# A change to a kernel

A Trainium2 kernel in raw Bass. Each change is traced through the code before it is run; then its result is given, and at the end why.

## The inputs

From the reference program:

~~~python
D_MODEL = 1024
BATCH = 1
SEQ = 256
DEPTH = 1
NSA_HEADS = 8
NSA_KV_GROUPS = 2
NSA_HEADS_PER_GROUP = NSA_HEADS // NSA_KV_GROUPS
NSA_HEAD_DIM = 64
CMP_BLOCK = 32
CMP_STRIDE = 16
CMP_RATIO = CMP_BLOCK // CMP_STRIDE
CMP_HIDDEN = 256
SLC_BLOCK = 64
SLC_TOPK = 16
WINDOW = 512
Q_BLOCK = 128
GLA_HEADS = 4
GLA_KEY_DIM = 64
GLA_VAL_DIM = 128
GLA_RANK = 16
GLA_TAU = 16.0
GLA_CHUNK = 64
MOE_GROUPS = 4
MOE_EXPERTS_PER_GROUP = 8
MOE_N_EXPERTS = MOE_GROUPS * MOE_EXPERTS_PER_GROUP
MOE_TOPK = 2
MOE_D_FF = 512
ROPE_THETA = 10000.0
EPS = 1e-6
NEG_INF = -1e30
FORCED_SCORE = 1e4
NSA_Q_W = NSA_HEADS * NSA_HEAD_DIM
NSA_KV_W = NSA_KV_GROUPS * NSA_HEAD_DIM
GLA_QK_W = GLA_HEADS * GLA_KEY_DIM
GLA_V_W = GLA_HEADS * GLA_VAL_DIM
IN_SPLITS = (NSA_Q_W,) + (NSA_KV_W,) * 6 + (3 * NSA_HEADS, GLA_QK_W, GLA_QK_W, GLA_V_W, GLA_RANK, GLA_V_W, D_MODEL, D_MODEL)
IN_WIDTH = sum(IN_SPLITS)
DEPTH_2 = 2
GRID_W = 64
CTX_LEN = 256
NORM_EPS = 1e-6
HEAD_DIM = 64
A_HEADS = 8
def setup_inputs(seed=0):
    out = dict(first_inputs(seed))
    for name, value in second_inputs(seed + 1).items():
        if name != "x":
            out[name + "_2"] = value
    return out
def setup_inputs(seed=0):
    import zlib
    import numpy as np
    out = dict(_drawn_inputs(seed))
    spreads = {}
    factors = {'cmp_pos_k': 8.0,
     'cmp_b1_k': 8.0,
     'cmp_b2_k': 8.0,
     'cmp_pos_v': 3.959,
     'cmp_b1_v': 8.0,
     'cmp_b2_v': 5.321,
     'gla_norm_g': 3.635,
     'b_grp': 3.368,
     'b_exp': 6.514,
     'g_final': 2.736,
     'ada_b_2': 7.038,
     'norm_g_2': 8.0,
     'a_sink_2': 8.0,
     'b_q_norm_g_2': 8.0,
     'b_w_uq_2': 4.258,
     'b_kv_norm_g_2': 8.0,
     'c_rpb_2': 8.0}
    for name, (base, spread) in spreads.items():
        noise = np.random.default_rng([zlib.crc32(name.encode()), seed]).standard_normal(out[name].shape)
        drawn = base * np.exp(spread * noise) if base else spread * noise
        out[name] = __import__('jax').numpy.asarray(drawn.astype(out[name].dtype))
    for name, factor in factors.items():
        out[name] = (out[name] * factor).astype(out[name].dtype)
    return out
~~~

## The kernel

This version passes the check below. Parts that the changes do not touch are left out, as marked.

~~~python
from collections import namedtuple
from contextlib import ExitStack
import numpy as np
import concourse.bass as bass
from concourse import mybir
from concourse.alu_op_type import AluOpType as ALU
F32 = mybir.dt.float32
F32R = mybir.dt.float32r
I32 = mybir.dt.int32
U32 = mybir.dt.uint32
ACT = mybir.ActivationFunctionType
X = mybir.AxisListType.X
# ... lines 13 to 15 left out
GROUP = 4
CAP = 128 // GROUP
# ... lines 18 to 23 left out
CONST = [("ident", 128), ("nhalf", 16), ("inv", 32), ("desc", 8), ("iota", 64), ("pick", 2), ("minus", 1), ("sel", 120), ("bd", 8), ("fold", 30), ("causal", 256),
# ... lines 25 to 34 left out
def bc(ap, axis, n):
    a = ap.unsqueeze(axis)
    shape = list(a.shape)
    shape[axis] = n
    return a.to_broadcast(shape)
class Banks:
    def __init__(self, ps, full, evac):
        self.ps, self.full, self.evac = ps, full, evac
# ... lines 43 to 71 left out
        self.e, self.sem, self.n = e, sem, 0
# ... lines 73 to 100 left out
class Weights:
# ... lines 102 to 108 left out
    def take(self, name):
        ring = self.fours if name[0] in "GUD" else self.context if self.context and name.startswith("ctx/") else self.ring
        key, src, i = (self.side, name), self.source[name.split("/")[-1]], ring.next()
        self.n[i] += 16
        self.tiles[key] = Tile(shaped(self.views[i], src.shape), src, self.sems[i], self.n[i], i)
        self.order.append(key)
        under = self.over.get(i, (i,))
        self.ahead_of[key] = list(dict.fromkeys(self.last[x] for x in under if x in self.last))
        self.fresh[key] = [x for x in under if x not in self.last]
        for x in under:
            self.last[x] = key
# ... lines 120 to 136 left out
def build(nc, d, out):
    with ExitStack() as ctx:
        sems = {}
        def sem(name):
            if name not in sems:
                sems[name] = ctx.enter_context(nc.semaphore(name))
            return sems[name]
        def sb(name, shape, dt=F32):
            return ctx.enter_context(nc.sbuf_tensor(name, shape, dt))
        ps = [ctx.enter_context(nc.psum_tensor(f"ps{i}", [128, 512], F32)) for i in range(8)]
        bank = Banks(ps, [sem(f"full{i}") for i in range(8)], [sem(f"evac{i}") for i in range(8)])
# ... lines 148 to 212 left out
        places_ = m("places", [128, 2, 32, CAP])
# ... lines 214 to 246 left out
        key = m("key", [128, 2, 32])
        cnt = m("cnt", [128, 1])
        flag = m("flag", [1, 1], I32)
# ... lines 250 to 279 left out
        def C(name):
            a, n = const_o[name]
            return cst[:, a:a + n]
# ... lines 283 to 285 left out
        ident = C("ident")
        nhalf = C("nhalf")
# ... lines 288 to 391 left out
        def rest_splits(e, who, sp, name, more=0):
            upto = min(sp.names.index(name) + 1 + more, len(sp.names))
            for j in range(sp.at.get(who, 0), upto):
                if sp.on_pool[j] == (who == "pool"):
                    w = W[sp.names[j]]
                    e.wait_ge(sp.whole, j + 1)
                    e.tensor_tensor(sp.b(j), w.v, sp.a(j).bitcast(F32), ALU.subtract).then_inc(sp.parts[j % NAB], 1)
# ... lines 399 to 404 left out
        def pe_lin_steps(e, sp, name, A, B, cols, tiles, on_pool=(), ring_=None):
            use_ = {i: bank.take(ring_ or ALL, name) for i in tiles}
            for c in range(4):
# ... lines 408 to 410 left out
                for i in tiles:
# ... lines 412 to 414 left out
                    for k in range(2):
                        x = 2 * c + k
                        ins = three(e, t.ps[:, 0:cols], (A[:, x, ts], B[:, x, ts]), (a[:, k, 0:cols], b[:, k, 0:cols]), x == 0, x == 7)
# ... lines 418 to 430 left out
        def pe_linT_steps(e, sp, name, A, B, on_pool=()):
            use_ = [bank.take(ALL, name) for _ in range(4)]
            for c in range(4):
# ... lines 434 to 436 left out
                for x in range(4):
# ... lines 438 to 440 left out
                    for k in range(2):
                        n = 2 * c + k
                        ins = three(e, t.ps[:, 0:256], (a[:, k, cs], b[:, k, cs]), (A[:, n, :], B[:, n, :]), n == 0, n == 7)
# ... lines 444 to 491 left out
        def act_norm(e, name, n, i, A, shifted):
            for k0 in (0, 4):
# ... lines 494 to 499 left out
                e.activation(A[:, k0:k0 + 4, i * 128:(i + 1) * 128], bT[:, (c - 1) % 3, :].rearrange("p (k t) -> p k t", k=4),
                             ACT.Copy).then_inc(upper, 1)
        def norm_part(e, c, i, A, B):
# ... lines 503 to 505 left out
            e.tensor_tensor(B[o], bT[:, (c - 1) % 3, :].rearrange("p (k t) -> p k t", k=4), A[o].bitcast(F32),
                            ALU.subtract).then_inc(lower, 1)
        def pool_norm(e, i, A, B):
            for _ in range(2):
                norm_part(e, norm_pool.up(), i, A, B)
# ... lines 511 to 567 left out
        def dve_attend(e, at, steps, bias_ready=None):
            for step in range(at.n + 4):
                yield
                i = step - 1 + at.soon
                if 0 <= i < at.n:
# ... lines 573 to 580 left out
                    elif u["mode"] == "biased":
# ... lines 582 to 586 left out
                        steps.did(e.tensor_reduce(m[:, 4:5], t.ps[:, 256:512], X, ALU.max))
                        steps.after()
                    else:
                        steps.did(e.tensor_reduce(m[:, 0:1], t.ps[:, 0:nk], X, ALU.max))
# ... lines 591 to 641 left out
        def pool_attend(e, at, steps):
            for step in range(at.n + 4):
# ... lines 644 to 646 left out
                if 0 <= i < at.n:
# ... lines 648 to 652 left out
                    ins = e.tensor_tensor(m[:, 4:5], m[:, 2:3], C("minus"), ALU.pow)
# ... lines 654 to 690 left out
        def pe_pairs(e, at, need=(), idle=0):
# ... lines 692 to 694 left out
            for step in range(at.n + 2):
                if step < at.n:
# ... lines 697 to 701 left out
                    if not at.halves:
                        order.sort(key=lambda o: o[1])
# ... lines 704 to 736 left out
        def dve_pairs(e, at, ready=None):
            for step in range(at.n + 3):
                p = step - 3
                if p >= 0:
                    t, z = bank[at.tag + "_o"][p], at.pairs[p]["z"]
                    e.wait_ge(t.full, t.n)
                    chain(e.tensor_tensor(z, t.ps[:, 128:256], z, ALU.mult))
# ... lines 744 to 749 left out
                if step < at.n:
# ... lines 751 to 753 left out
                    for hp in range(2):
# ... lines 755 to 762 left out
                        else:
                            e.tensor_reduce(m[:, hp:hp + 1], t.ps[:, :], X, ALU.min).then_inc(pair_top, 1)
# ... lines 765 to 794 left out
        def pool_pairs(e, at, before_=None):
            for step in range(at.n):
# ... lines 797 to 809 left out
                e.tensor_tensor(m[:, 4:6], m[:, 2:4], C("minus").to_broadcast([128, 2]), ALU.pow).then_inc(pair_rec, 1)
# ... lines 811 to 815 left out
        def out_lower(e, zT, c, n, done):
            e.wait_ge(o_upper, n)
            e.tensor_tensor(UB[:, 2 * c:2 * c + 2, :], zT[:, 2 * c:2 * c + 2, :], UA[:, 2 * c:2 * c + 2, :].bitcast(F32), ALU.subtract).then_inc(done, 1)
# ... lines 819 to 862 left out
        def dve_modulations(e):
            for l in range(2):
                for c in range(6):
# ... lines 866 to 871 left out
                    e.tensor_reduce(o, t.ps[:, :].rearrange("p (j g x) -> p j x g", j=4, g=4)[:, :, 0:2, :], X, ALU.add).then_inc(t.evac, 1)
# ... lines 873 to 888 left out
        def pool_decayed(e):
            for l, m in enumerate(STEPS):
                for j in range(2):
# ... lines 892 to 896 left out
                    e.tensor_tensor(half_of(E[:, j, :], m, 1), v[:, :, 1, :], mid, ALU.subtract)
                    ins = e.tensor_tensor(half_of(E[:, j, :], m, 0), mid, v[:, :, 0, :], ALU.subtract)
# ... lines 899 to 970 left out
        def dve_decayed(e):
# ... lines 972 to 997 left out
            for i in range(2):
# ... lines 999 to 1007 left out
                V_.did(e.tensor_reduce(ss[:, 4 * i:4 * i + 4], E[:, :, :].rearrange("p a b -> p (a b)").rearrange("p (h e) -> p h e", h=4), X, ALU.add))
# ... lines 1009 to 1080 left out
        def dve_nsa(e):
            def masked(p):
                i, m = NSA_PAIRS[p][1], st[:, p % 4, :]
                n = 128 * (i + 1)
                for hp in range(2):
# ... lines 1086 to 1089 left out
                    for kind in range(2):
                        o = slice(kind * n, kind * n + n)
                        ins = e.tensor_tensor_reduce(bS[:, hp, o], t.ps[:, o], C("causal")[:, 256 - n:], 1.0, 3e38, ALU.add, ALU.min,
# ... lines 1093 to 1133 left out
        def pool_nsa(e):
            def roots(p):
# ... lines 1136 to 1138 left out
                G_.did(e.tensor_tensor(m[:, 0:4], m[:, 4:8], C("minus").to_broadcast([128, 4]), ALU.pow))
# ... lines 1140 to 1143 left out
        def window_pairs():
            for i in range(2):
                for j in range(4):
                    ts, g = slice(i * 128, (i + 1) * 128), j // 2
                    yield {"q": [qaT[half(hp), j, ts] for hp in range(2)],
                           "k": [(0, 256, [kaTx[half(hp), g, :] for hp in range(2)]), (256, 256, [kaTc[half(hp), hp, g, :] for hp in range(2)])],
                           "mask": [C("amask")[:, i * 512:(i + 1) * 512]] * 2, "sink": S("sink")[:, 2 * j:2 * j + 2],
# ... lines 1151 to 1200 left out
        def pe_first(e):
# ... lines 1202 to 1276 left out
            for m in range(2):
                for c in range(2):
                    o = (2 * m + c) * 30
                    ins = e.matmul(t.ps[:, o:o + 30], hsum[:, m * 256 + c * 128:m * 256 + (c + 1) * 128], C("fold"), start=True, stop=True)
# ... lines 1281 to 1300 left out
            e.matmul(t.ps[0:120, 0:128], C("sel")[0:15, :], vc[0:15, :, :].rearrange("p g d -> p (g d)"), start=True, stop=True).then_inc(t.full, 1)
# ... lines 1302 to 1370 left out
        def act_upper(e, name, i, A, n0):
            for k0 in (0, 4):
                t = bank[name][n0 + k0 // 4]
                e.wait_ge(t.full, t.n)
                e.activation(A[:, k0:k0 + 4, i * 128:(i + 1) * 128], blocks(t), ACT.Copy).then_inc(upper_out, 1)
        upper_out = sem("upper_out")
        n_upper = Count()
        def dve_lower(e, name, i, A, B, n0):
            for k0 in (0, 4):
# ... lines 1380 to 1382 left out
                e.tensor_tensor(B[o], blocks(t), A[o].bitcast(F32), ALU.subtract).then_inc(t.evac, 1)
# ... lines 1384 to 1472 left out
        def rope_half(e, dst1, dst2, x1, x2, co, si, tmps, done=None):
# ... lines 1474 to 1480 left out
            e.tensor_tensor(dst1, a, b, ALU.subtract)
# ... lines 1482 to 1493 left out
        def chain(ins):
            V_.did(ins)
            V_.after()
        def dve_first(e):
# ... lines 1498 to 1518 left out
            chain(e.tensor_copy(posf[:, :], post[:, :]))
            chain(e.tensor_tensor(ang[:, :, :], bc(C("inv"), 1, 3), bc(posf[:, :], 2, 32), ALU.mult))
# ... lines 1521 to 1525 left out
            chain(e.tensor_scalar(rr[:, :, :], ang[:, :, :], 1.0 / twopi, magic, ALU.mult, ALU.add))
            chain(e.tensor_scalar(rr[:, :, :], rr[:, :, :], -magic, None, ALU.add))
            for c in (hi, mid, lo):
                chain(e.scalar_tensor_tensor(out=ang[:, :, :], in0=rr[:, :, :], scalar=-c, in1=ang[:, :, :], op0=ALU.mult, op1=ALU.add))
# ... lines 1530 to 1537 left out
            chain(e.tensor_tensor(rr[:, :, :], rr[:, :, :], rr[:, :, :], ALU.mult))
            chain(e.tensor_scalar(cos[:, :, :], rr[:, :, :], -2.0, 1.0, ALU.mult, ALU.add))
# ... lines 1540 to 1569 left out
            chain(e.scalar_tensor_tensor(out=la[:, :, :], in0=la[:, :, :], scalar=0.0, in1=tmp[:, :, :], op0=ALU.min, op1=ALU.subtract))
            chain(e.tensor_scalar(la[:, :, :], la[:, :, :], 1.0 / 16.0, None, ALU.mult))
# ... lines 1572 to 1618 left out
            e.tensor_tensor(vcd.rearrange("p (g h d) -> p g h d", g=2, h=4), bc(t.ps[0:120, 0:128].rearrange("p (g d) -> p g d", g=2), 2, 4),
                            bc(C("bd")[0:120, :].rearrange("p (g h) -> p g h", g=2), 3, 64), ALU.mult).then_inc(t.evac, 1)
            pc = [rt[:, i, 0:120].rearrange("p (h n) -> p h n", h=8) for i in range(2)]
            for i in range(2):
                t = bank["cmp_s"][i]
                e.wait_ge(t.full, t.n)
                e.tensor_tensor(pc[i], t.ps[:, 0:120].rearrange("p (h n) -> p h n", h=8), bc(C("cmpadd")[:, 15 * i:15 * i + 15], 1, 8),
                                ALU.add).then_inc(t.evac, 1)
                e.wait_ge(t.evac, t.n)
                chain(e.tensor_reduce(st[:, i, :], pc[i], X, ALU.min))
                e.tensor_tensor(pc[i], pc[i], bc(st[:, i, :], 2, 15), ALU.subtract).then_inc(c_top, 1)
            for i in range(2):
                e.wait_ge(c_exp, i + 1)
                e.tensor_reduce(st[:, 2 + i, :], pc[i], X, ALU.add).then_inc(c_sum, 1)
                e.wait_ge(c_sum, i + 1)
                chain(e.tensor_tensor(pc[i], pc[i], bc(C("cmpok")[:, 15 * i:15 * i + 15], 1, 8), ALU.mult))
# ... lines 1635 to 1678 left out
        def pool_first(e):
# ... lines 1680 to 1702 left out
            for i in range(2):
                e.wait_ge(c_sum, i + 1)
                G_.did(e.tensor_tensor(st[:, 2 + i, :], st[:, 2 + i, :], C("minus").to_broadcast([128, 8]), ALU.pow))
# ... lines 1706 to 2055 left out
                        e.wait_ge(cadded, 2 * c + i)
                    e.tensor_tensor(scratch, t.ps[:, :], growc[:, c * 512:c * 512 + 512], ALU.mult).then_inc(t.evac, 1)
                    e.wait_ge(t.evac, t.n)
                    e.tensor_tensor(o, o, scratch, ALU.add).then_inc(cadded, 1)
                yield
            yield
            e.wait_ge(crooted, 2)
            for i in range(2):
                e.tensor_scalar(diagc(i), ident, frs[:, i:i + 1], None, ALU.mult).then_inc(cdiag, 1)
            yield
            if gathered:
                e.wait_ge(*gathered)
            for i in range(2):
                dve_plain_norm(e, "cnorm2", i, i, Uc2, Amod[:, 1, 1, :], mod[:, 1, 0:8, 1])
            yield
            yield from quiet(3)
            t = bank["ctx/c5"][1]
            e.wait_ge(t.full, t.n)
            e.tensor_copy(vcc[:, 1, 512:1024], t.ps[:, :]).then_inc(t.evac, 1)
            yield
            yield from quiet(4)
        def pool_context(e):
            yield from quiet(4)
            e.wait_ge(csquared, 1)
            G_.did(e.tensor_scalar(fss[:, 0:4], fss[:, 0:4], EPS, None, ALU.add))
            G_.after()
            e.tensor_tensor(frs[:, 0:4], fss[:, 0:4], nhalf[:, 0:4], ALU.pow).then_inc(crooted, 1)
            e.wait_ge(crooted, 1)
            for hp in range(2):
                if hp == 1:
                    e.wait_ge(cka_zero, 1)
                e.memset(kaTc[64 - 64 * hp:128 - 64 * hp, hp, :, :], 0.0).then_inc(cka_zero, 1)
            e.wait_ge(cka_zero, 2)
            yield
            yield from quiet(12 + 4 + 8 + 8)
            yield from pool_attend(e, CWIN, G_)
            yield from pool_attend(e, CLAT, G_)
            yield from quiet(10)
            e.wait_ge(csquared, 2)
            G_.did(e.tensor_scalar(fss[:, 0:2], fss[:, 0:2], EPS, None, ALU.add))
            G_.after()
            e.tensor_tensor(frs[:, 0:2], fss[:, 0:2], nhalf[:, 0:2], ALU.pow).then_inc(crooted, 1)
            yield
            yield
            yield
            yield from quiet(8)
        class Pace:
            def __init__(self, steps):
                self.steps = steps
                self.work, self.at = 0, 0
            def go(self):
                self.at += 1
                n = 0
                while self.work < ctx_target(self.at):
                    w = next(self.steps, self)
                    if w is self:
                        break
                    self.work += w
                    n += 1
                paces.append(n)
            def follow(self):
                some(self.steps, paces[self.at])
                self.at += 1
            def rest(self):
                while next(self.steps, self) is not self:
                    pass
        def some(steps, n):
            for _ in range(n):
                next(steps)
        paces = []
        wr = S("wr").rearrange("p (k n) -> p k n", k=8)
        lg = bT[:, 2, 256:328].rearrange("p (i n) -> p i n", i=2)
        R = bT[:, 2, 0:256].rearrange("p (i n) -> p i n", i=2)
        A = bT[:, 2, 328:392].rearrange("p (i n) -> p i n", i=2)
        ve = vT[:, :, :].rearrange("p k t -> p (k t)").rearrange("p (a k j) -> p a k j", a=2, k=8)
        gwt = bP[:, 0, :].rearrange("p (a i e j) -> p a i e j", a=2, i=2, e=GROUP)
        sw = bP[:, 1, :].rearrange("p (a t) -> p a t", a=2)
        sl, hp_, hT = bS[:, 0, :], (bS[:, 1, :], bP[:, 2, :]), bT[:, 0:2, :]
        yk = grow
        GROUPS = 32 // GROUP
# ... lines 2136 to 2144 stand in the diff
            for i in range(2):
                t = bank.take(MOE, "router")
                free(e, t)
# ... lines 2148 to 2154 stand in the diff
            mm(e, t.ps[:, 0:32], [(C("before"), A[:, 0, :])])
            mm(e, t.ps[:, 32:64], [(C("ones"), A[:, 0, :]), (C("before"), A[:, 1, :])])
            mm(e, t.ps[:, 64:96], [(C("ones"), A[:, 0, :]), (C("ones"), A[:, 1, :])]).then_inc(t.full, 1)
            some(steps, 1)
            for b in range(4, 8):
                e.wait_ge(bank.evac[b], bank.n[b])
        def act_route(e, steps):
            for c in range(2):
                for i in range(2):
                    e.wait_ge(*emptied(f"out{c}", i))
            act_squares(e, [h[:, 0, :], h[:, 1, :]], 0)
            e.wait_ge(rooted, 3)
            e.activation(turned_rows(0), h[:, 0, :].rearrange("p (d k) -> p k d", k=8), ACT.Copy, scale=rs[:, 0:1]).then_inc(scaled_h, 1)
            for top, done, x in ((grp_top, grp_exp, R[:, :, 1:5]), (e2_top, e2_exp, R[:, :, 50:51])):
                e.wait_ge(top, 1)
                e.activation(x, x, ACT.Exp).then_inc(done, 1)
            some(steps, 4)
        def pool_route(e):
            pool_rsqrt(e, 0, 2, (squared, 3))
        def dve_route(e, steps):
            for i in range(2):
                for k0 in (0, 4):
                    t = bank["vT"][2 * i + k0 // 4]
                    e.wait_ge(t.full, t.n)
                    e.tensor_tensor(vT[:, k0:k0 + 4, i * 128:(i + 1) * 128], blocks(t), bc(S("gffn")[:, k0:k0 + 4], 2, 128),
                                    ALU.mult).then_inc(t.evac, 1)
            e.wait_ge(rooted, 3)
            e.tensor_scalar(turned_rows(1), h[:, 1, :].rearrange("p (d k) -> p k d", k=8), rs[:, 1:2], None, ALU.mult).then_inc(scaled_h, 1)
            for i, t in enumerate(bank["router"]):
                e.wait_ge(t.full, t.n)
                e.scalar_tensor_tensor(out=lg[:, i, :], in0=t.ps[:, 0:36], scalar=rs[:, i:i + 1], in1=S("brout"),
                                       op0=ALU.mult, op1=ALU.add).then_inc(t.evac, 1)
            for t in bank["router"]:
                e.wait_ge(t.evac, t.n)
            g4, e32 = lg[:, :, 0:4], lg[:, :, 4:36].rearrange("p i (g e) -> p i g e", g=4)
            m1, eg, sg, oh4 = R[:, :, 0:1], R[:, :, 1:5], R[:, :, 5:6], R[:, :, 6:10]
            in8, oh8, oh8b, t8 = R[:, :, 16:24], R[:, :, 24:32], R[:, :, 32:40], R[:, :, 40:48]
            ma, mb, e2, dn, c1, c2 = (R[:, :, 48 + n:49 + n] for n in range(6))
            tb_ = R[:, :, 64:96]
            def first_max(oh, x, top, n):
                chain(e.tensor_tensor(oh, x, top.to_broadcast([128, 2, n]), ALU.is_equal))
                chain(e.tensor_tensor(oh, oh, bc(C("desc")[:, 8 - n:8], 1, 2), ALU.mult))
                chain(e.tensor_reduce(dn[:, :, 0], oh, X, ALU.max))
# ... lines 2198 to 2205 stand in the diff
                chain(e.tensor_tensor(groups[:, i], e32[:, i], bc(oh4[:, i], 2, 8), ALU.mult))
                chain(e.tensor_reduce(in8[:, i], groups[:, i].rearrange("p g e -> p e g"), X, ALU.add))
            chain(e.tensor_reduce(ma[:, :, 0], in8, X, ALU.max))
            first_max(oh8, in8, ma, 8)
# ... lines 2210 to 2220 stand in the diff
            chain(e.reciprocal(c1, dn))
            chain(e.tensor_tensor(c2, c1, e2, ALU.mult))
            chain(e.tensor_tensor(oh8, oh8, c1.to_broadcast([128, 2, 8]), ALU.mult))
            chain(e.tensor_tensor(oh8b, oh8b, c2.to_broadcast([128, 2, 8]), ALU.mult))
            chain(e.tensor_tensor(oh8, oh8, oh8b, ALU.add))
# ... lines 2226 to 2243 stand in the diff
                return CTX_NORM2 * (at - CTX_FROM) / (CTX_LAST - CTX_FROM)
            return CTX_NORM2 + (CTX_WORK - CTX_NORM2) * (at - CTX_LAST) / (CTX_POINTS - CTX_LAST)
        def pe_sparse(e, steps):
            pace = Pace(steps)
            def gather(p):
                for k0 in (0, 4):
                    t = sbank.take(MOE, "gather")
                    free(e, t)
                    e.wait_ge(placed, p * GROUP // 8 + 1)
                    e.wait_ge(scaled_h, 2)
                    for k in range(4):
                        ins = mm(e, t.ps[:, k * 128:(k + 1) * 128],
                                 [(xs[:, i, (k0 + k) * 128:(k0 + k + 1) * 128],
                                   places_[:, i, GROUP * p:GROUP * p + GROUP, :].rearrange("p e j -> p (e j)")) for i in range(2)])
                    ins.then_inc(t.full, 1)
            def up(p, n):
                t = sbank.take(MOE, n)
                free(e, t)
                for c in range(4):
                    name = f"{n.upper()}{p}.{c}"
                    if n == "g" and c % 2 == 0:
                        x = sbank["gather"][2 * p + c // 2]
                        e.wait_ge(x.evac, x.n)
                    w = W[name]
                    e.wait_ge(w.full, w.n)
                    for k in range(2):
                        for a in range(GROUP):
                            o = slice(CAP * a, CAP * a + CAP)
                            ins = e.matmul(t.ps[o, :], ve[:, p % 2, 2 * c + k, o], w.v[:, 2 * a + k, :], start=c + k == 0, stop=c + k == 4)
                    if c < 3:
                        ins.then_inc(up_used, 1)
                        W.release(name, up_used, 6 * p + 3 * (n == "u") + c + 1)
                    else:
                        ins.then_inc(t.full, 1)
                        W.release(name, t.full, t.n)
                    pace.go()
            def put_back(p):
                for x in sbank["weights"][p:p + 1] + sbank["y"][2 * p:2 * p + 2]:
                    e.wait_ge(x.evac, x.n)
                if p == GROUPS - 1:
                    for b in range(4):
                        e.wait_ge(bank.evac[b], bank.n[b])
                    for x in sbank["put"][-4:]:
                        e.wait_ge(x.evac, x.n)
                for i in range(2):
                    for c in range(2):
                        if p < GROUPS - 1:
                            t = sbank.take(MOE, "put")
                            free(e, t)
                            to, done = t.ps, t.full
                        else:
                            to, done = ps[2 * i + c], summed
                        e.matmul(to[:, :], sw[:, p % 2, i * 128:(i + 1) * 128], yk[:, p % 2, c * 512:c * 512 + 512],
                                 start=True, stop=True).then_inc(done, 1)
            def weights(p):
                t = sbank.take(MOE, "weights")
                free(e, t)
                e.wait_ge(weighed, p + 1)
                for i in range(2):
                    ins = e.transpose(t.ps[:, i * 128:(i + 1) * 128], gwt[:, p % 2, i].rearrange("p e j -> p (e j)"), ident)
                ins.then_inc(t.full, 1)
            def down(p):
                x = sbank["turn"][p]
                e.wait_ge(x.evac, x.n)
                use_ = [sbank.take(MOE, "y") for _ in range(2)]
                for f in range(4):
                    w = W[f"D{p}.{f}"]
                    e.wait_ge(w.full, w.n)
                    for c, t in enumerate(use_):
                        if f == 0:
                            free(e, t)
                        for a in range(GROUP):
                            o = slice(CAP * a, CAP * a + CAP)
                            ins = e.matmul(t.ps[o, :], hT[:, p % 2, f * 128 + CAP * a:f * 128 + CAP * a + CAP],
                                           w.v[:, a, c * 512:c * 512 + 512], start=f == 0, stop=f == 3)
                        if f == 3:
                            ins.then_inc(t.full, 1)
                    if f < 3:
                        ins.then_inc(down_used, 1)
                        W.release(f"D{p}.{f}", down_used, 3 * p + f + 1)
                    else:
                        W.release(f"D{p}.{f}", t.full, t.n)
                    pace.go()
            def turn(p):
                t, x = sbank.take(MOE, "turn"), sbank["u"][p]
                free(e, t)
                e.wait_ge(x.evac, x.n)
                for f in range(4):
                    ins = e.transpose(t.ps[:, f * 128:(f + 1) * 128], hp_[p % 2][:, f * 128:(f + 1) * 128], ident)
                ins.then_inc(t.full, 1)
            gather(0)
            for p in range(GROUPS):
                up(p, "g")
                if p > 0:
                    put_back(p - 1)
                up(p, "u")
                weights(p)
                if p < GROUPS - 1:
                    gather(p + 1)
                turn(p)
                down(p)
            pace.rest()
            put_back(GROUPS - 1)
        def act_sparse(e, steps):
            pace = Pace(steps)
            for p in range(GROUPS):
                for _ in range(4):
                    pace.follow()
                t = sbank["g"][p]
                e.wait_ge(t.full, t.n)
                if p > 0:
                    x = sbank["u"][p - 1]
                    e.wait_ge(x.evac, x.n)
                e.activation(sl, t.ps[:, :], ACT.Silu).then_inc(t.evac, 1)
                for _ in range(4):
                    pace.follow()
                t = sbank["turn"][p]
                e.wait_ge(t.full, t.n)
                if p >= 2:
                    x = sbank["y"][2 * (p - 2) + 1]
                    e.wait_ge(x.full, x.n)
                e.activation(hT[:, p % 2, :], t.ps[:, :], ACT.Copy).then_inc(t.evac, 1)
                for _ in range(4):
                    pace.follow()
                for c in range(2):
                    t = sbank["y"][2 * p + c]
                    e.wait_ge(t.full, t.n)
                    if p >= 2:
                        x = sbank["put"][4 * (p - 2) + 3]
                        e.wait_ge(x.full, x.n)
                    e.activation(yk[:, p % 2, c * 512:c * 512 + 512], t.ps[:, :], ACT.Copy).then_inc(t.evac, 1)
            pace.rest()
        def dve_sparse(e, steps):
            pace = Pace(steps)
            def gathered(p):
                for k0 in (0, 4):
                    t = sbank["gather"][2 * p + k0 // 4]
                    e.wait_ge(t.full, t.n)
                    if p >= 2:
                        x = sbank["u"][p - 2]
                        e.wait_ge(x.full, x.n)
                    e.tensor_tensor(ve[:, p % 2, k0:k0 + 4, :], t.ps[:, :].rearrange("p (k j) -> p k j", k=4),
                                    bc(S("gffn")[:, k0:k0 + 4], 2, 128), ALU.mult).then_inc(t.evac, 1)
            def added(p):
                for i in range(2):
                    for c in range(2):
                        n = 4 * p + 2 * i + c
                        t, o = sbank["put"][n], h[:, i, c * 512:c * 512 + 512]
                        e.wait_ge(t.full, t.n)
                        if p > 0:
# ... lines 2394 to 2405 stand in the diff
                if p > 0:
                    added(p - 1)
                for _ in range(4):
                    pace.follow()
                t, g = sbank["u"][p], sbank["g"][p]
                e.wait_ge(t.full, t.n)
                e.wait_ge(g.evac, g.n)
                if p >= 2:
                    x = sbank["turn"][p - 2]
                    e.wait_ge(x.full, x.n)
                e.tensor_tensor(hp_[p % 2], t.ps[:, :], sl, ALU.mult).then_inc(t.evac, 1)
                t = sbank["weights"][p]
                e.wait_ge(t.full, t.n)
                if p >= 2:
                    x = sbank["put"][4 * (p - 2) + 3]
                    e.wait_ge(x.full, x.n)
                e.tensor_copy(sw[:, p % 2, :], t.ps[:, 0:256]).then_inc(t.evac, 1)
                if p < GROUPS - 1:
                    gathered(p + 1)
                for _ in range(4):
                    pace.follow()
            pace.rest()
        def pool_sparse(e, steps):
            pace = Pace(steps)
            e.wait_ge(routing, COMBINED)
            for p in range(GROUPS):
                e.wait_ge(placed, p * GROUP // 8 + 1)
                if p >= 2:
                    x = sbank["weights"][p - 2]
                    e.wait_ge(x.full, x.n)
                e.tensor_tensor(gwt[:, p % 2], places_[:, :, GROUP * p:GROUP * p + GROUP, :],
                                bc(comb[:, :, GROUP * p:GROUP * p + GROUP], 3, CAP), ALU.mult).then_inc(weighed, 1)
                for _ in range(12):
                    pace.follow()
            pace.rest()
        dbank = Banks(ps, [None] * 4 + [sem(f"moe_full{i}") for i in range(4)], [None] * 4 + [sem(f"moe_evac{i}") for i in range(4)])
        DENSE = Ring(4, 5, 6, 7)
        d_silu, d_h, d_down = sem("many_silu"), sem("many_h"), sem("many_down")
        combT = bP[0:32, 0, 0:256]
        cb = bP[:, 1, :].rearrange("p (a t) -> p a t", a=2)
        dsl = bP[:, 2, :].rearrange("p (a t) -> p a t", a=2)
        dhT = places_[:, :, :, :].rearrange("p i e j -> p (i e j)").rearrange("p (a f t) -> p a f t", a=2, f=4)
        def pe_dense(e, steps):
            def up(x):
                t = dbank.take(DENSE, "cb")
                free(e, t)
                if x == 0:
                    g = dbank["combT"][0]
                    e.wait_ge(g.evac, g.n)
                e.matmul(t.ps[:, 0:256], ident[0:32, x:x + 1].to_broadcast([32, 128]), combT, start=True, stop=True).then_inc(t.full, 1)
                for c in range(4):
                    for n in "gu":
                        W[f"{n}{x}.{c}"]
                for f in range(4):
                    t = dbank.take(DENSE, "f")
                    free(e, t)
                    for n, o in (("g", 0), ("u", 256)):
                        for k in range(8):
                            w = W[f"{n}{x}.{k // 2}"]
                            if f == 0 and k % 2 == 0:
                                e.wait_ge(w.full, w.n)
                            ins = e.matmul(t.ps[:, o:o + 256], w.v[:, k % 2, f * 128:(f + 1) * 128], vT[:, k, :], start=k == 0, stop=k == 7)
                    ins.then_inc(t.full, 1)
                for c in range(4):
                    for n in "gu":
                        W.release(f"{n}{x}.{c}", t.full, t.n)
            def down(x):
                e.wait_ge(d_h, 4 * x + 4)
                for f in range(4):
                    w = W[f"d{x}.{f}"]
                    e.wait_ge(w.full, w.n)
                for i in range(2):
                    for c in range(2):
                        ins = mm(e, ps[2 * i + c][:, :], [(dhT[:, x % 2, f, i * 128:(i + 1) * 128], W[f"d{x}.{f}"].v[:, 0, c * 512:c * 512 + 512])
                                                          for f in range(4)], start=x == 0, stop=x == 31)
                        if x == 31:
                            ins.then_inc(summed, 1)
                if x < 31:
                    ins.then_inc(d_down, 1)
                for f in range(4):
# ... lines 2486 to 2503 left out
            e.wait_ge(routing, COMBINED)
# ... lines 2505 to 2604 left out
        def rope_pairs(e, x1, x2, i, ca, sa_, n, r, done=None):
            co = bc(C(ca).rearrange("p (i r) -> p i r", i=4)[:, i, :], 1, n)
            si = bc(C(sa_).rearrange("p (i r) -> p i r", i=4)[:, i, :], 1, n)
            rope_half(e, x1, x2, x1, x2, co, si, [rt[:, x, 0:n * r].rearrange("p (h r) -> p h r", h=n) for x in range(4)], done)
        def pe_second(e):
            ALL.at = 4
            later = pe_later(e)
            some(later, 2)
            e.wait_ge(moe_done, 4)
            pe_rows_to_T(e, "norm1", 1)
            some(later, 2)
            e.wait_ge(lower, 7)
            first = pe_lin_steps(e, S2, "qa", UA, UB, 512, range(2), (1, 3))
            some(first, 2)
# ... lines 2619 to 2660 left out
            some(later, 2)
            pe_rows_to_T(e, "norm2", 2)
            some(later, 2)
            e.wait_ge(lower, 11)
            first = pe_linT_steps(e, S2, "c0", UA, UB)
            some(first, 2)
# ... lines 2667 to 2786 left out
        def dve_mean_squares(e, cols, n, c0):
            for i in range(2):
                chain(e.tensor_tensor_reduce(room[:, 0:n], cols(i), cols(i), 1.0, 0.0, ALU.mult, ALU.add, ss[:, c0 + i:c0 + i + 1]))
            e.tensor_scalar(ss[:, c0:c0 + 2], ss[:, c0:c0 + 2], 1.0 / n, EPS, ALU.mult, ALU.add).then_inc(low_sum2, 1)
        def dve_second(e):
# ... lines 2792 to 2802 left out
            chain(e.tensor_tensor_reduce(room2, scaled_rows[1], scaled_rows[1], 1.0, 0.0, ALU.mult, ALU.add, ss[:, 5:6]))
            chain(e.tensor_scalar(ss[:, 6:8], ss[:, 0:2], EPS, EPS, ALU.add, ALU.mult))
# ... lines 2805 to 2843 left out
            chain(e.tensor_copy(krp[:, :, :], cq[:, :, 384:416]))
# ... lines 2845 to 2873 left out
            chain(e.tensor_scalar(nsink[:, :], S("sink"), -1.0, None, ALU.mult))
# ... lines 2875 to 2922 left out
        def pool_second(e):
# ... lines 2924 to 2947 left out
            def bias(p):
# ... lines 2949 to 2954 left out
                e.tensor_tensor(Bm[:, 2 * i:2 * i + 2, 0:256].rearrange("p h (r k) -> p h r k", k=64), bc(bc(C("colmask"), 1, 4), 1, 2),
                                w.v[:, :, 256 * i:256 * i + 256].rearrange("p h (r k) -> p h r k", k=64), ALU.subtract).then_inc(bias_set, 1)
# ... lines 2957 to 3024 left out
        def experts(e, few, many, planned=False):
            e.wait_ge(routing, FLAGGED)
            v = e.value_load(flag[:, :])
            c = counts()
            with e.If(v < CAP + 1):
# ... lines 3030 to 3102 left out
def constants():
# ... lines 3104 to 3135 left out
    o["iota"] = np.tile(np.arange(1, 65), (128, 1))
# ... lines 3137 to 3232 left out
~~~

## The check

Each version is built for the chip and then run in the instruction-level simulator with its race detector on. The run must end, and the outputs must be finite and agree with the reference within bounds. A version can fail by a data race, a semaphore race, a deadlock, NaN or inf, wrong values, a read of memory that it has not written, or a refusal by the build. The simulator fills memory that was never written with NaN and refuses most reads of bytes that still belong to an earlier tile. The race detector takes semaphore waits and drains, with what follows from them, as order. Queue order serves between TensorE's matmuls and transposes, except in the row-tile case below; on another engine it does not order a compute instruction's write after an earlier compute instruction's read, whatever the distance. It also counts as data races, when nothing orders them, two engines on one PSUM bank and 32-partition quadrant, reads included; two matmuls from different row tiles of one tiling mode into one bank and quadrant; and two Pool instructions in which different Q7 cores both read or both write the same 16 partitions, the cores being counted from each operand's start partition. A wait on an engine's compute instruction covers its earlier compute instructions. Most reads of SBUF or PSUM bytes last written under another tensor's name are refused, padding included.

## Change 1, to the kernel above

~~~diff
--- before.py
+++ after.py
@@ -2136,9 +2136,15 @@
         scaled_h = sem("scaled_h")
         grp_top, grp_exp, e2_top, e2_exp = (sem(n) for n in ("grp_top", "grp_exp", "e2_top", "e2_exp"))
         routing, summed, moe_done = (sem(n) for n in ("routing", "summed", "moe_done"))
-        ONEHOT, COMBINED, KEYED, FLAGGED = 1, 2, 3, 4
+        ONEHOT, KEYED, FLAGGED, COMBINED = 1, 2, 3, 4
         def turned_rows(i):
             return xs[:, i, :].rearrange("p (k d) -> p k d", k=8)
+        placed = sem("placed")
+        def place_eight(e, x):
+            e.wait_ge(routing, KEYED)
+            for i in range(2):
+                ins = e.tensor_tensor(places_[:, i, x:x + 8, :], bc(C("iota")[:, 0:CAP], 1, 8), bc(key[:, i, x:x + 8], 2, CAP), ALU.is_equal)
+            ins.then_inc(placed, 1)
         def pe_route(e, steps):
             for i in range(2):
                 pe_to_T(e, "vT", lambda k: h[:, i, :].rearrange("p (d k) -> p k d", k=8)[:, k, :], 8, MOE, emptied("out0", i), emptied("out1", i))
@@ -2148,7 +2154,7 @@
                 e.wait_ge(*emptied("vT", 2 * i))
                 e.wait_ge(*emptied("vT", 2 * i + 1))
                 mm(e, t.ps[:, 0:36], [(vT[:, k, i * 128:(i + 1) * 128], wr[:, k, :]) for k in range(8)]).then_inc(t.full, 1)
-            some(steps, 3)
+            some(steps, 2)
             t = bank.take(MOE, "count")
             free(e, t)
             e.wait_ge(routing, ONEHOT)
@@ -2198,8 +2204,6 @@
                 chain(e.tensor_tensor(oh, oh, dn.to_broadcast([128, 2, n]), ALU.is_equal))
             chain(e.tensor_reduce(m1[:, :, 0], g4, X, ALU.max))
             e.tensor_tensor(eg, g4, m1.to_broadcast([128, 2, 4]), ALU.subtract).then_inc(grp_top, 1)
-            e.wait_ge(grp_exp, 1)
-            chain(e.tensor_reduce(sg[:, :, 0], eg, X, ALU.add))
             first_max(oh4, g4, m1, 4)
             groups = tb_.rearrange("p i (g e) -> p i g e", g=4)
             for i in range(2):
@@ -2210,11 +2214,22 @@
             chain(e.scalar_tensor_tensor(out=t8, in0=oh8, scalar=NEG, in1=in8, op0=ALU.mult, op1=ALU.add))
             chain(e.tensor_reduce(mb[:, :, 0], t8, X, ALU.max))
             first_max(oh8b, t8, mb, 8)
-            e.tensor_tensor(e2, mb, ma, ALU.subtract).then_inc(e2_top, 1)
             chain(e.tensor_tensor(t8, oh8, oh8b, ALU.add))
             av = A.rearrange("p i (g e) -> p i g e", g=4)
             e.tensor_tensor(av[:, 0], bc(t8[:, 0], 1, 4), bc(oh4[:, 0], 2, 8), ALU.mult)
             e.tensor_tensor(av[:, 1], bc(t8[:, 1], 1, 4), bc(oh4[:, 1], 2, 8), ALU.mult).then_inc(routing, 1)
+            e.tensor_tensor(e2, mb, ma, ALU.subtract).then_inc(e2_top, 1)
+            t = bank["count"][0]
+            e.wait_ge(t.full, t.n)
+            e.wait_ge(routing, ONEHOT)
+            e.scalar_tensor_tensor(out=key[:, :, :], in0=t.ps[:, 0:64].rearrange("p (i e) -> p i e", i=2), scalar=1.0, in1=A,
+                                   op0=ALU.add, op1=ALU.mult).then_inc(routing, 1)
+            e.tensor_reduce(cnt[:, :], t.ps[:, 64:96], X, ALU.max).then_inc(t.evac, 1)
+            e.wait_ge(t.evac, t.n)
+            e.tensor_copy(flag[:, :], cnt[0:1, :]).then_inc(routing, 1)
+            place_eight(e, 0)
+            e.wait_ge(grp_exp, 1)
+            chain(e.tensor_reduce(sg[:, :, 0], eg, X, ALU.add))
             e.wait_ge(e2_exp, 1)
             chain(e.tensor_scalar(dn, e2, 1.0, None, ALU.add))
             chain(e.tensor_tensor(dn, dn, sg, ALU.mult))
@@ -2226,18 +2241,10 @@
             cv = comb[:, :, :].rearrange("p i (g e) -> p i g e", g=4)
             e.tensor_tensor(cv[:, 0], bc(oh8[:, 0], 1, 4), bc(oh4[:, 0], 2, 8), ALU.mult)
             e.tensor_tensor(cv[:, 1], bc(oh8[:, 1], 1, 4), bc(oh4[:, 1], 2, 8), ALU.mult).then_inc(routing, 1)
-            t = bank["count"][0]
-            e.wait_ge(t.full, t.n)
-            e.wait_ge(routing, ONEHOT)
-            e.scalar_tensor_tensor(out=key[:, :, :], in0=t.ps[:, 0:64].rearrange("p (i e) -> p i e", i=2), scalar=1.0, in1=A,
-                                   op0=ALU.add, op1=ALU.mult).then_inc(routing, 1)
-            e.tensor_reduce(cnt[:, :], t.ps[:, 64:96], X, ALU.max).then_inc(t.evac, 1)
-            e.wait_ge(t.evac, t.n)
-            e.tensor_copy(flag[:, :], cnt[0:1, :]).then_inc(routing, 1)
             some(steps, 4)
         sbank = Banks(ps, [None] * 4 + [sem(f"moe_full{i}") for i in range(4)], [None] * 4 + [sem(f"moe_evac{i}") for i in range(4)])
         up_used, down_used = sem("up_used"), sem("down_used")
-        placed, weighed = sem("placed"), sem("weighed")
+        weighed = sem("weighed")
         CTX_WORK, CTX_POINTS, CTX_FROM, CTX_LAST, CTX_NORM2 = 1901, 94, 8, 81, 1552
         def ctx_target(at):
             if at <= CTX_LAST:
@@ -2394,12 +2401,9 @@
                             x = sbank["put"][n - 4]
                             e.wait_ge(x.evac, x.n)
                         e.tensor_tensor(o, o, t.ps[:, :], ALU.add).then_inc(t.evac, 1)
-            e.wait_ge(routing, KEYED)
-            for x in range(0, 32, 8):
-                for i in range(2):
-                    ins = e.tensor_tensor(places_[:, i, x:x + 8, :], bc(C("iota")[:, 0:CAP], 1, 8), bc(key[:, i, x:x + 8], 2, CAP), ALU.is_equal)
-                ins.then_inc(placed, 1)
             gathered(0)
+            for x in range(8, 32, 8):
+                place_eight(e, x)
             for p in range(GROUPS):
                 for _ in range(4):
                     pace.follow()
~~~

### Trace

1. Hunks in order.
- Constants: `ONEHOT, KEYED, FLAGGED, COMBINED = 1, 2, 3, 4`. `placed` is created earlier, and `place_eight` writes `places_[:, i, x:x+8, :]`.
- `pe_route`: `some(steps, 3)` becomes `some(steps, 2)`.
- `dve_route`: the wait on `grp_exp` and the `sg` sum move down. `e2` moves behind the one-hot `A` writes. The `key`, `cnt` and `flag` block moves before the combine, followed by `place_eight(e, 0)`.
- The old `key`/`flag` block is removed, and `weighed` is declared alone.
- `dve_sparse`: `gathered(0)` comes first, then `place_eight` for x = 8, 16, 24.

2. Does `routing` still name its events? All four increments come from Vector.
- `av[:, 1]` gives 1. Then `e.wait_ge(routing, ONEHOT)` precedes the `key` write, which gives 2.
- The `cnt` reduction increments `t.evac`. Vector waits for it, then the `flag` copy gives 3.
- The combine's `cv[:, 1]` gives 4.
- The evac wait covers the earlier `key` write, so 2 precedes 3. `place_eight` waits for 2 before reading `key`. The names match the new order, and no second engine supplies an increment.

3. Could an engine read `comb` too soon, now that `experts` waits only for `FLAGGED` = 3? `pool_sparse` has `e.wait_ge(routing, COMBINED)`, now 4, before `comb` is read. In the dense part a printed line also waits for `COMBINED`. `flag` itself is complete at 3. The surrounding dense lines are left out; the printed wait has the right new value.

4. Exponentials.
- `eg` is written with `grp_top`, and ScalarE exponentiates it in place. `first_max(oh4, g4, m1, 4)` touches `oh4`, `dn`, `g4` and `m1`, which are R columns 6 to 9, column 51, the logits and column 0. `eg` is columns 1 to 4, so ScalarE's rewrite overlaps nothing.
- `sg` (column 5) is now summed after `e.wait_ge(grp_exp, 1)`, still before `dn*sg`.
- `e2` is column 50, from `mb` and `ma` at 49 and 48. Both were finished by chained operations, and `first_max(oh8b, t8, mb, 8)` changes neither. ScalarE waits for `e2_top`, and Vector waits for `e2_exp` before `dn = e2 + 1`.
- No value is used before it exists.

5. Can the earlier wait for `count` close a cycle?
- PE needs the `vT` evacuations, two context steps, `free`, and `routing` >= 1.
- Vector gives the `vT` evacuations and `ONEHOT` before it waits for `count`. ScalarE's exponentials need `grp_top` and `e2_top`, and both are issued before that wait.
- PE formerly ran three context steps before `count` while Vector ran its four after it. Now PE runs two there, which asks for strictly less.
- No cycle arises here.

6. `place_eight` operands: the output is `[128, 8, 32]`. Iota is broadcast over 8 and `key` over 32, in SBUF on Vector, with `is_equal`. The two i values write disjoint rows, and the increment sits on the second. For x = 0 `placed` becomes 1; for 8, 16, 24 it becomes 2, 3, 4.

7. Does each consumer ask for a value that arrives?
- `gather(p)` waits for `p*4//8 + 1`: p = 0 and 1 ask 1, p = 2 asks 2, p = 4 asks 3, p = 7 asks 4.
- `gathered(0)` on Vector waits for `gather(0)`, which needs `placed` = 1 (already given in the route) and `scaled_h` = 2, given by ScalarE and by Vector before the router scores. Vector then does the other three.
- `pool_sparse` uses the same formula. Each slice read is inside a finished eight.

8. Is writing `places_` before the branch safe against `dhT`, the same bytes in the dense path? The dense up result needs `combT`, made from `comb`, whose `COMBINED` increment follows `place_eight(0)` on Vector. Waiting for 4 covers the earlier writes. As for older users, the printed old writer also came behind Vector's waits for `grp_exp` and `e2_exp` and behind the four context steps at the end of `dve_route`. What lies under `m("places")` is left out, so that part stays unverified. The PE's `count` full, already waited for, covers earlier PE reads.

9. `ve` is written by `gathered(0)` over `vT`. Its earlier readers are the router matmuls, whose full waits Vector already took. Moving it ahead of placement leaves that unaffected.

10. Context steps: PE takes 2 + 1 = 3 before the branch, while ScalarE and Vector each take 4. Does the lost step matter? `ctx_target(at)` is zero or negative up to at = 8, so `go` takes nothing for eight points. ScalarE and Vector follow the same counts.

11. If Vector's step s needs PE's step s, the lead is fatal. At its fourth step Vector would stop before `gathered(0)`, while PE waits for the gather's evac in `up(0, "g")`. The same would happen before `turn`, which waits for the `u` evac. If Vector's step needs only PE's step s-1 or earlier, PE has issued that in the `go` of the same point, and everything proceeds. The printed `dve_attend` yields first and then takes `i = step - 1 + at.soon`, which suggests a lag of at least one. PE's context body and the first four Vector steps are left out.

12. Can generators run out? `go` stops cleanly on exhaustion, but `some` in `follow` calls `next(steps)` with no default. After point 94 the target exceeds 1901, so `go` may drain PE's steps. Vector ends with `quiet(4)` and Pool with `quiet(8)`. Whether these pads exceed PE's tail cannot be formed from the printed lines.

13. Weighing. The reordered semaphore values, the exponentials, `placed` and `key` all hold. The riskiest new access is the write of `places_` ahead of the branch, ordered by `e.wait_ge(routing, KEYED)` and by the `COMBINED` wait on the dense side. The remaining doubt is the lost PE context step. It would show first as a deadlock, or else as an exhausted generator in the build. The visible one-step lag of the followers leans towards it being absorbed. The forecast is a pass, with deadlock as the main alternative.

Verdict before the run: it passes the check (chance of passing: 64 in 100).

### Result

The version deadlocked.

~~~text
DeadlockException: Deadlock detected!
simulate(): machine quiescent with 19 timeline(s) still parked — deadlock:
  core 0 I-10704: parked on SemWait { wait: SyncWait { sync_type: semaphore, id: 100, ant_name: Some("full0"), wait_mode: sem_ge_imm, wait_value: Some(19), wait_reg: None }, receive_overhead_ns: 8 }
  core 0 I-13281: parked on SemWait { wait: SyncWait { sync_type: semaphore, id: 232, ant_name: Some("moe_evac1"), wait_mode: sem_ge_imm, wait_value: Some(1), wait_reg: None }, receive_overhead_ns: 7 }
  core 0 I-15707: parked on SemWait { wait: SyncWait { sync_type: semaphore, id: 208, ant_name: Some("csquared"), wait_mode: sem_ge_imm, wait_value: Some(1), wait_reg: None }, receive_overhead_ns: 35 }
[cut]
~~~

## Trying a fix

Step 10 of the trace had counted the lost PE step. `full0` at 19 fits ScalarE in its fourth context step, whose matmul PE has not issued; `moe_evac1` at 1 fits Vector in `dve_sparse`, waiting for the evac of `g`; `csquared` at 1 is Pool's wait in `pool_context`. `some(steps, 2)` set it off: PE needs four steps.

~~~diff
--- before.py
+++ after.py
@@ -2155,5 +2155,5 @@
                 e.wait_ge(*emptied("vT", 2 * i + 1))
                 mm(e, t.ps[:, 0:36], [(vT[:, k, i * 128:(i + 1) * 128], wr[:, k, :]) for k in range(8)]).then_inc(t.full, 1)
-            some(steps, 2)
+            some(steps, 3)
             t = bank.take(MOE, "count")
             free(e, t)
~~~

PE again takes 3 + 1 = 4 context steps before the branch, as ScalarE and Vector do, so ScalarE's fourth step finds its matmul issued. Vector took no context step before its `count` wait in the passing kernel either, so PE's three steps close no new cycle. The moved blocks stay. The main remaining risk is the early write of `places_`, whose older users are left out and which the deadlock may have hidden. Chance of passing: 85 in 100.

The patched version passed the check.

The run confirms that a third PE context step before `count` ends the deadlock and that the early `places_` write passes; the patched version was not run on a chip. The patch cures the fault and gives up only the change's shortening of PE's way to `count`. That `full0` belongs to ScalarE and `moe_evac1` to Vector rests on left-out lines.

## Why change 1 failed

The rule is that an unfulfilled wait stops its engine's queue, so a follower whose producer's step is never issued stops for good. It comes from the message together with the code. Before the change `some(steps, 3)` and `some(steps, 1)` protected these lines. The Trainium skill's page on debugging hangs lists unsatisfiable semaphore waits as a cause of hangs, so a chip would hang too (not run).

The trace in hindsight. Step 11 went wrong. It set out a fatal case and then leaned away from it with `i = step - 1 + at.soon` in `dve_attend`. That lag belongs to the attention steps. Printed `pool_context` begins with `yield from quiet(4)` and only then waits for `csquared` 1; its `pool_attend` calls come after 32 further quiet steps. That Vector's attention steps come as late is inferred from Pool's, since Vector's first steps are left out; a lag there says nothing about the first four steps.

The printed evidence was the balance 3 + 1 = 4, broken on one side with no step added elsewhere. Step 10 counted it correctly, yet step 13 leaned towards the doubt being absorbed.

Step 5 called the change "strictly less" and found no cycle. It examined only the road to `count`, where the dropped producer step did no harm; the followers' fourth step comes later. The reordered `routing` values stand, since the patched version keeps that order.

To carry over. When a change drops or delays a generator step on the producing engine of a lockstep schedule, compare the totals of all engines at the next mutual wait. Treat a follower's extra step as a deadlock candidate unless its own wait is shown to be met.
